# A change to a kernel

A Trainium2 kernel in Tile. Each change is traced through the code before it is run; then its result is given, and at the end why.

## The inputs

From the reference program:

~~~python
D_MODEL = 1024
BATCH = 1
SEQ = 1024
DEPTH = 1
N_HEADS = 8
N_KV_HEADS = 2
HEAD_DIM = 64
WINDOW = 128
BLOCK = 128
ATTN_Q = N_HEADS * HEAD_DIM
ATTN_KV = N_KV_HEADS * HEAD_DIM
N_BUCKETS = 32
MAX_EXACT = N_BUCKETS // 2
MAX_DISTANCE = 128
GM_WIDTH = 512
GM_GROUPS = 4
GM_GROUP_DIM = GM_WIDTH // GM_GROUPS
GM_CHUNK = 128
IN_WIDTH = ATTN_Q + 2 * ATTN_KV + 2 * GM_WIDTH + 2 * D_MODEL
N_GROUPS = 4
EXPERTS_PER_GROUP = 8
N_EXPERTS = N_GROUPS * EXPERTS_PER_GROUP
TOP_K = 2
D_EXPERT = 512
MOE_BLOCK = 128
EPS = 1e-6
NEG = -1e30
kernel_name = 'hybrid_swa_gmlp_hmoe_adaln'
_drawn_inputs = setup_inputs
def setup_inputs(seed: int = 0) -> dict:
    key = jax.random.key(seed)
    ks = jax.random.split(key, 26)
    def nrm(k, shape, scale):
        return jax.random.normal(k, shape, jnp.float32) * scale
    L = DEPTH
    return {
        'x': nrm(ks[0], (BATCH, SEQ, D_MODEL), 1.0),
        'c': nrm(ks[1], (BATCH, D_MODEL), 1.0),
        'positions': jnp.broadcast_to(jnp.arange(SEQ, dtype=jnp.int32), (BATCH, SEQ)),
        'rel_bias': nrm(ks[2], (N_BUCKETS, N_HEADS), 0.5),
        'w_ada': nrm(ks[3], (L, D_MODEL, 6 * D_MODEL), D_MODEL ** -0.5),
        'b_ada': nrm(ks[4], (L, 6 * D_MODEL), 0.02),
        'norm1_g': 1.0 + nrm(ks[5], (L, D_MODEL), 0.02),
        'w_in': nrm(ks[6], (L, D_MODEL, IN_WIDTH), D_MODEL ** -0.5),
        'sinks': nrm(ks[7], (L, N_HEADS), 0.5),
        'gm_ln_g': 1.0 + nrm(ks[8], (L, GM_WIDTH), 0.02),
        'gm_ln_b': nrm(ks[9], (L, GM_WIDTH), 0.02),
        'gm_w_s': nrm(ks[10], (L, GM_GROUPS, GM_CHUNK, GM_CHUNK), GM_CHUNK ** -0.5),
        'gm_b_s': 1.0 + nrm(ks[11], (L, GM_GROUPS, GM_CHUNK), 0.02),
        'p_a': nrm(ks[12], (L, ATTN_Q, D_MODEL), ATTN_Q ** -0.5),
        'p_b': nrm(ks[13], (L, GM_WIDTH, D_MODEL), GM_WIDTH ** -0.5),
        'w_o': nrm(ks[14], (L, D_MODEL, D_MODEL), D_MODEL ** -0.5),
        'norm2_g': 1.0 + nrm(ks[15], (L, D_MODEL), 0.02),
        'w_router_g': nrm(ks[16], (L, D_MODEL, N_GROUPS), D_MODEL ** -0.5),
        'b_router_g': nrm(ks[17], (L, N_GROUPS), 0.01),
        'w_router_e': nrm(ks[18], (L, D_MODEL, N_EXPERTS), D_MODEL ** -0.5),
        'b_router_e': nrm(ks[19], (L, N_EXPERTS), 0.01),
        'w_gate': nrm(ks[20], (L, N_EXPERTS, D_MODEL, D_EXPERT), D_MODEL ** -0.5),
        'w_up': nrm(ks[21], (L, N_EXPERTS, D_MODEL, D_EXPERT), D_MODEL ** -0.5),
        'w_down': nrm(ks[22], (L, N_EXPERTS, D_EXPERT, D_MODEL), D_EXPERT ** -0.5),
        'final_g': 1.0 + nrm(ks[23], (D_MODEL,), 0.02),
    }
def setup_inputs(seed=0):
    import zlib
    import numpy as np
    out = dict(_drawn_inputs(seed))
    spreads = {}
    factors = {'sinks': 37.422,
     'gm_ln_g': 54.196,
     'gm_ln_b': 47.918,
     'gm_b_s': 33.557,
     'b_router_g': 52.989,
     'b_router_e': 23.293,
     'final_g': 25.107,
     'rel_bias': 4.708,
     'norm2_g': 7.633}
    for name, (base, spread) in spreads.items():
        noise = np.random.default_rng([zlib.crc32(name.encode()), seed]).standard_normal(out[name].shape)
        drawn = base * np.exp(spread * noise) if base else spread * noise
        out[name] = jnp.asarray(drawn.astype(out[name].dtype))
    for name, factor in factors.items():
        out[name] = (out[name] * factor).astype(out[name].dtype)
    return out
~~~

## The kernel

This version passes the check below. Parts that the changes do not touch are left out, as marked.

~~~python
import math
from contextlib import ExitStack
import numpy as np
import concourse.bass as bass
import concourse.tile as tile
from concourse import mybir
from concourse.bass import ds
from concourse._compat import with_exitstack
F32 = mybir.dt.float32
F32R = mybir.dt.float32r
BF16 = mybir.dt.bfloat16
I32 = mybir.dt.int32
U32 = mybir.dt.uint32
AF = mybir.ActivationFunctionType
OP = mybir.AluOpType
AX = mybir.AxisListType
P = 128
D = 1024
T = 1024
HT = 512
NEG = -1e30
EPS = 1e-6
# ... lines 23 to 33 stand in the diff
    n = np.maximum(np.asarray(n), 0)
    nf = np.maximum(n, 1).astype(np.float32)
    large = 16 + (np.log(nf / np.float32(16)) / np.float32(math.log(8.0)) * np.float32(16)).astype(np.int32)
    return np.where(n < 16, n, np.minimum(large, 31))
BUCKETS = _bucket(np.arange(129))
THRESHOLDS = [int(np.argmax(BUCKETS >= i)) for i in range(1, 32)]
class Ring:
    def __init__(self, bufs):
        self.bufs, self.items, self.tiles, self.issued = bufs, [], {}, 0
    def add(self, load):
        self.items.append(load)
        return len(self.items) - 1
    def upto(self, n):
        while self.issued <= min(n, len(self.items) - 1):
# ... lines 48 to 52 left out
class Jobs:
# ... lines 54 to 58 left out
    def hook(self, i, fn):
        self.jobs[i][2].append(fn)
# ... lines 61 to 72 left out
def block_kernel(ctx: ExitStack, tc: tile.TileContext, x, c, positions, rel_bias, w_ada, b_ada,
# ... lines 74 to 79 left out
    PE, DVE, ACT, POOL, SP = nc.tensor, nc.vector, nc.scalar, nc.gpsimd, nc.sync
    def f(ap):
        return ap.bitcast(F32)
    keep = ctx.enter_context(tc.tile_pool(name="keep", bufs=1))
    big = ctx.enter_context(tc.tile_pool(name="big", bufs=7))
# ... lines 85 to 87 left out
    def nm(s):
        uid[0] += 1
        return f"{s}_{uid[0]}"
    def bigt(shape, dt=F32):
        return big.tile([P] + shape, dt, name=nm("big"), tag="big")
    def bank(shape=(512,)):
        return psum.tile([P] + list(shape), F32, name=nm("ps"), tag="ps")
# ... lines 95 to 97 left out
        PE.matmul(ps, lh, rh, start=start, stop=False)
        PE.matmul(ps, lh, rl, start=False, stop=False)
        PE.matmul(ps, ll, rh, start=False, stop=stop)
    biasd = dram.tile([9, P * 3072], F32, name="biasd")
    zd = dram.tile([2 * T, D], F32, name="zd")
    h2d = dram.tile([T, D], F32, name="h2d")
    jp = keep.tile([P, P], I32, name="jp")
    POOL.iota(jp, pattern=[[1, P]], base=0, channel_multiplier=-1)
    ident = keep.tile([P, P], F32, name="ident")
    DVE.tensor_scalar(ident, jp, 0.0, None, op0=OP.is_equal)
# ... lines 108 to 112 left out
    rc = keep.tile([P, 8, 2, 2], I32, name="rc")
    iota_c = keep.tile([P, 4], I32, name="iota_c")
# ... lines 115 to 127 left out
    NT = NE + len(more)
    tok_s = keep.tile([P, 4], I32, name="tok_s")
    ord_i = keep.tile([1, NE], I32, name="ord_i")
    ovf_i = keep.tile([1, NO], I32, name="ovf_i")
    tot_i = keep.tile([1, 1], I32, name="tot_i")
# ... lines 133 to 142 left out
    blk = keep.tile([P, 4, NT], F32, name="blk")
    prow_i = keep.tile([P, 2], I32, name="prow_i")
# ... lines 145 to 151 left out
    for g in range(4):
        for r in range(7):
            for b, n in enumerate(PLAN[g][r]):
                at = NE + more.index((g, r)) if b else 4 + 7 * g + r
                col = slice(at, at + 1)
# ... lines 157 to 161 left out
    def rsqrt(pool, v, n, scale):
        t = pool.tile([P, 3, n], F32, name=nm("rsq"), tag="rsq")
        y, a, h = t[:, 0], t[:, 1], t[:, 2]
        DVE.tensor_scalar(a, v, scale, EPS, op0=OP.mult, op1=OP.add)
        DVE.tensor_scalar(h, v, -0.5 * scale, -0.5 * EPS, op0=OP.mult, op1=OP.add)
        DVE.tensor_scalar(a.bitcast(I32), a.bitcast(I32), 1, None, op0=OP.arith_shift_right)
        DVE.tensor_scalar(y.bitcast(I32), a.bitcast(I32), -1.0, float(MAGIC), op0=OP.mult, op1=OP.add)
# ... lines 169 to 180 left out
    sm = p1.enter_context(tc.tile_pool(name="p1sm", bufs=2))
    tri_b = pc.tile([P, P], BF16, name="tri_b")
    DVE.tensor_scalar(tri_b, jp, 0.0, None, op0=OP.is_gt)
    ones_b = keep.tile([P, P], BF16, name="ones_b")
    DVE.memset(ones_b, 1.0)
    wide = sm.tile([P, 512], BF16, name="wide", tag="ht")
# ... lines 187 to 189 left out
    iota_i = keep.tile([P, P], I32, name="iota_i")
    POOL.iota(iota_i, pattern=[[1, P]], base=0, channel_multiplier=0)
    iota_u = pc.tile([P, NE], U32, name="iota_u")
    POOL.iota(iota_u, pattern=[[1, NE]], base=0, channel_multiplier=0)
    ebase = pc.tile([1, NE], BF16, name="ebase")
    DVE.tensor_scalar(ebase, iota_i[0:1, 0:NE], 1024.0, None, op0=OP.mult)
    raw_ada = {}
    def load_ada_q(i):
        t = bigt([8, 2, 256])
        for k0, k1 in ((0, 6), (6, 8)):
            for w, c0 in ((0, D), (1, 0)):
# ... lines 201 to 204 left out
    def load_x(h):
        t = bigt([4, D])
# ... lines 207 to 210 left out
    def acc_init(c0):
        a = sm.tile([P, 512], F32, name=nm("acc"), tag="acc", bufs=2)
# ... lines 213 to 238 left out
    pos2 = pc.tile([93, 2, 11], I32, name="pos2")
    rb = pc.tile([P, 32, 8], F32, name="rb")
    def first_loads():
        for a, b, row in ((0, 8, c), (8, 16, norm1_g), (16, 32, b_ada[:, 0:2 * D]), (32, 40, norm2_g),
                          (40, 44, gm_ln_g), (44, 48, gm_ln_b)):
            ACT.dma_start(c32[a:b], row.rearrange("o (k p) -> (o k) p", p=P))
# ... lines 245 to 265 left out
        DVE.tensor_scalar(cs, cs, 0.5, 0.5, op0=OP.mult, op1=OP.add)
# ... lines 267 to 283 left out
    def hi_lo_int(src, hi, lo, tmp):
        DVE.tensor_scalar(tmp, src, 16, None, op0=OP.arith_shift_right)
        DVE.tensor_copy(hi, tmp)
        DVE.tensor_scalar(tmp, src, 65535, None, op0=OP.bitwise_and)
        DVE.tensor_copy(lo, tmp)
    ph = pc.tile([93, 2, 2, 11], F32, name="ph")
    pti = pc.tile([93, 2, 11], I32, name="pti")
    pd = pc.tile([93, 2, 11], F32, name="pd")
    pok = pc.tile([93, 1], F32, name="pok")
    flag_i = pc.tile([1, 1], I32, name="flag_i")
    def pos_flag():
# ... lines 295 to 297 left out
        DVE.tensor_scalar(pd[:, 1], pd[:, 0], 1.0, None, op0=OP.is_equal)
# ... lines 299 to 302 left out
    def bias_general():
        posflag = nc.values_load(flag_i[0:1, 0:1], min_val=0, max_val=1)
        with tc.If(posflag > 0):
            ppad = dram.tile([1, 1152], I32, name="ppad")
# ... lines 307 to 314 left out
            with tc.For_i(0, 8, 1) as b:
                gA = bigt([16, 256])
                bt = gA[:, 0:8].rearrange("p a b -> p (a b)")
                kh, kl, dh, dl, wr, bk, tm = (gA[:, 8 + i] for i in range(7))
                gi_ = sm.tile([P, 512], I32, name="gi_", tag="ht")
                gj_ = sm.tile([P, 2], I32, name="gj_", tag="gj_")
                ki, kt, qi, qt = gi_[:, 0:256], gi_[:, 256:512], gj_[:, 0:1], gj_[:, 1:2]
                gq = sm.tile([P, 2], F32, name="gq", tag="gq")
# ... lines 323 to 336 left out
                DVE.scalar_tensor_tensor(wr, dh, -32768.0, wr, op0=OP.is_equal, op1=OP.mult)
# ... lines 338 to 342 left out
                for h in range(8):
                    o = bt[:, 256 * h:256 * h + 256]
                    DVE.tensor_copy(o, ngm)
                    for j in range(32):
                        DVE.tensor_scalar(tm, bk, float(j), rb[:, j, h:h + 1], op0=OP.is_equal, op1=OP.mult)
                        DVE.tensor_tensor(tm, tm, val, op=OP.mult)
                        DVE.tensor_tensor(o, o, tm, op=OP.add)
# ... lines 350 to 354 left out
    rowd = [dram.tile([1, D], F32, name=f"rowd{i}") for i in range(4)]
    RW = {}
    def rows_load(which):
        for i in which:
            tg = ("ra", "rb", "rc")[i]
            t = sm.tile([P, D], F32, name=nm(tg), tag=tg, bufs=1)
            SP.dma_start(t, bcast(rowd[i], D))
            RW[i] = t
    def w_pab(c0):
        def load():
            t = st_tile([8, 256])
            for i, w in enumerate((p_a, p_b)):
# ... lines 367 to 385 left out
        return DVE.tensor_tensor(lo, src, f(hi), op=OP.subtract)
    def split_piece(raw):
        hi = hl.tile([P] + list(raw.shape[1:]), F32R, name=nm("hi"), tag="hi")
# ... lines 389 to 391 left out
    R = {}
    hT, qT, KH, VV, UV, Y, M = {}, {}, {}, {}, {}, {}, {}
    def x_sq(h, i):
        if i == 0:
            R["ss", h] = sm.tile([P, 4], F32, name=nm("ss"), tag="ss")
        junk = xw.tile([P, D], F32, name=nm("junk"), tag="xw")
        ACT.activation(junk, xh[h][:, i], AF.Square, accum_out=R["ss", h][:, i:i + 1])
    def x_norm(h, i0, n):
        t = xh[h]
        ss = R["ss", h]
        rsqrt(sm, ss[:, i0:i0 + n], n, 1.0 / D)
        for j in range(i0, i0 + n):
            if j % 2:
                ACT.mul(t[:, j], t[:, j], ss[:, j:j + 1])
            else:
                DVE.tensor_scalar(t[:, j], t[:, j], ss[:, j:j + 1], None, op0=OP.mult)
# ... lines 408 to 411 left out
        ps = bank()
# ... lines 413 to 415 left out
    def hT_ev(h, k):
        ps = xps.pop((h, k))
        ht = sm.tile([P, HT], F32, name=nm("ht"), tag="ht")
        ACT.activation(ht, ps, AF.Identity, bias=sh1c[:, k:k + 1], scale=Gc[:, k:k + 1])
# ... lines 420 to 436 left out
    def ada_cols(i):
        raw, a = raw_ada.pop(i), R.pop(("acc", i))
        ps = bank((2, 2))
        s = slice(2 * i, 2 * i + 2)
        for w in range(2):
            for d in range(2):
                sl = slice(d * P, d * P + P)
                PE.matmul(ps[:, w, d:d + 1], raw[:, 0, w, sl], ones[:, 0:1], start=True, stop=False)
                PE.matmul(ps[:, w, d:d + 1], a[:, w, sl], ones[:, 0:1], start=False, stop=True)
# ... lines 446 to 497 left out
    def evac_kv(h):
        def ev(s, ps):
# ... lines 500 to 507 left out
            else:
                vt = sm.tile([P, HT], F32, name=nm("ht"), tag="ht")
# ... lines 510 to 513 left out
        ps = bank((4, P))
# ... lines 515 to 533 left out
    def attn_qk(h, b, g):
        s = xw.tile([P, 4, 256], F32, name=nm("s"), tag="xw")
        bt = A_.pop(("bias", h, b, g))
        m = sm.tile([P, 4, 4], F32, name=nm("m"), tag="m", bufs=3)
# ... lines 538 to 565 left out
    def attn_t(h, b, g):
        p = A_.pop(("p", h, b, g))
        r = []
        hi = sm.tile([P, 2, 512], F32R, name=nm("pth"), tag="ra", bufs=1)
        lo = sm.tile([P, 2, 512], F32R, name=nm("ptl"), tag="rb", bufs=1)
# ... lines 571 to 577 left out
    def attn_pv(h, b, g):
        r = A_.pop(("pt", h, b, g))
        ps = bank()
# ... lines 581 to 584 left out
        oc = sm.tile([64, 512], F32, name=nm("oc"), tag="oc", bufs=1)
        ACT.copy(oc, ps[64:128])
        o = sm.tile([P, 2, P], F32, name=nm("o"), tag="o", bufs=2)
        pv = ps[0:64].rearrange("p (a e n) -> p e a n", a=2, e=2)
        ov = oc.rearrange("p (a e n) -> p e a n", a=2, e=2)
        DVE.tensor_tensor(o[0:64], pv[:, 0], ov[:, 0], op=OP.add)
        DVE.tensor_tensor(o[64:128], pv[:, 1], ov[:, 1], op=OP.add)
# ... lines 592 to 601 left out
    def gv_jobs(h, pi, ri):
        banks = []
        for kk in range(0, 8, 2):
# ... lines 605 to 607 left out
            def mm(kk=kk, slot=slot):
# ... lines 609 to 611 left out
                for tt in range(4):
                    for q in range(2):
                        k = kk + q
                        sl = slice(tt * P, tt * P + P)
                        mm3(banks[tt][:, 0:256], hT[h][0][:, k, sl], hT[h][1][:, k, sl], hi[:, q], lo[:, q],
# ... lines 617 to 623 left out
    def gm_ln(h):
        v = UV[h][1]
        mv = sm.tile([P, 4, 2], F32, name=nm("mv"), tag="mv")
        rs = sm.tile([P, 4], F32, name=nm("rs"), tag="rs")
        for tt in range(4):
            bst = sm.tile([P, 6], F32, name=nm("bst"), tag="bst")
# ... lines 630 to 632 left out
        rsqrt(sm, rs, 4, 1.0)
# ... lines 634 to 637 left out
        ps = bank((4, P))
# ... lines 639 to 642 left out
    def gm_sv(h, g):
        u, v = UV[h]
        bsr = R["bs"]
        ps = bank((4, P))
        for tt in range(4):
            PE.matmul(ps[:, tt], v[:, tt, g * P:g * P + P], wsT[:, g], start=True, stop=True)
        t = sm.tile([P, 4, P], F32, name=nm("ht"), tag="ht")
# ... lines 650 to 665 left out
    def pab_jobs(h, dp, ri):
# ... lines 667 to 688 left out
        def evb():
            for s in range(2):
# ... lines 691 to 693 left out
                for i, m in enumerate(M[h]):
# ... lines 695 to 706 left out
    cum = keep.tile([P, 2, NE], BF16, name="cum")
    X1 = {}
    def x1_part(t, n, ps):
        sl = slice(512 * n, 512 * n + 512)
        tm = sm.tile([P, 512], F32, name=nm("ht"), tag="ht")
        DVE.tensor_tensor(tm, ps, RW[0][:, sl], op=OP.mult)
        DVE.tensor_tensor(X1[t][:, sl], X1[t][:, sl], tm, op=OP.add)
        if n == 0:
            R["sq", t] = sm.tile([P, 2], F32, name=nm("sq"), tag="sq", bufs=4)
        ACT.activation(tm, X1[t][:, sl], AF.Square, accum_out=R["sq", t][:, n:n + 1])
    def r_setup():
        ps = bank()
# ... lines 719 to 721 left out
        DVE.tensor_tensor(wr, wr, g2c.unsqueeze(2).to_broadcast([P, 8, 40]), op=OP.mult)
# ... lines 723 to 725 left out
        ps = bank((4, P))
# ... lines 727 to 729 left out
    def r_pre(t, n):
        if n == 0:
            R["h", t] = xw.tile([P, D], F32, name=nm("h2"), tag="xw")
        sl = slice(512 * n, 512 * n + 512)
        POOL.tensor_tensor(R["h", t].rearrange("t (j p) -> t p j", j=8)[:, 64 * n:64 * n + 64],
                           X1[t][:, sl].rearrange("t (p j) -> t p j", j=8),
                           RW[2][:, sl].rearrange("t (p j) -> t p j", j=8), op=OP.mult)
    def r_sq(t):
        sq, ss = R.pop(("sq", t)), sm.tile([P, 1], F32, name=nm("rs"), tag="rs")
        DVE.tensor_tensor(ss, sq[:, 0:1], sq[:, 1:2], op=OP.add)
        rsqrt(sm, ss, 1, 1.0 / D)
        R["rs", t] = ss
    def r_logit(t):
        h2T = R.pop(("T", t))
        ps = bank()
        for k in range(8):
            PE.matmul(ps[:, 0:40], h2T[:, k], wr[:, k], start=(k == 0), stop=(k == 7))
        lg = sm.tile([P, 40], F32, name=nm("lg"), tag="lg")
        DVE.scalar_tensor_tensor(lg, ps[:, 0:40], R["rs", t], brt, op0=OP.mult, op1=OP.add)
        gm = sm.tile([P, 8], F32, name=nm("gm"), tag="gm")
        gi = sm.tile([P, 8], U32, name=nm("gi"), tag="gi")
        DVE.max(gm, lg[:, 0:8])
        DVE.max_index(gi, gm, lg[:, 0:8])
        pen = sm.tile([P, 4], F32, name=nm("pen"), tag="pen")
        DVE.tensor_tensor(pen, iota_u[:, 0:4], gi[:, 0:1].to_broadcast([P, 4]), op=OP.not_equal)
        le = sm.tile([P, 4, 8], F32, name=nm("le"), tag="le")
# ... lines 756 to 758 left out
        ei = sm.tile([P, 8], U32, name=nm("ei"), tag="ei")
        DVE.max(mx8[:, t], lef)
        DVE.max_index(ei, mx8[:, t], lef)
        oh = sm.tile([P, 2, NE], F32, name=nm("oh"), tag="oh")
        DVE.tensor_tensor(oh, iota_u.unsqueeze(1).to_broadcast([P, 2, NE]),
                          ei[:, 0:2].unsqueeze(2).to_broadcast([P, 2, NE]), op=OP.is_equal)
        Mb = sm.tile([P, NE], BF16, name=nm("Mb"), tag="Mb")
# ... lines 766 to 768 left out
    def r_rank(t):
        oh, Mb = R.pop(("oh", t))
        ps = bank()
        PE.matmul(ps[:, 0:NE], ones_b[0:1, :], ebase, start=True, stop=False)
        if t:
            PE.matmul(ps[:, 0:NE], ones_b, cum[:, t % 2], start=False, stop=False)
        PE.matmul(ps[:, 0:NE], tri_b, Mb, start=False, stop=True)
        sf = sm.tile([P, 2], F32, name=nm("sf"), tag="sf")
        jk = sm.tile([P, 2, NE], F32, name=nm("jk"), tag="jk")
        for k in range(2):
            DVE.scalar_tensor_tensor(jk[:, k], ps[:, 0:NE], 1.0, oh[:, k], op0=OP.mult, op1=OP.mult,
                                     accum_out=sf[:, k:k + 1])
        si = sm.tile([P, 2], I32, name=nm("si"), tag="si")
        DVE.tensor_copy(si, sf)
        DVE.tensor_scalar(rc[:, t, 0], si, 127, None, op0=OP.bitwise_and)
        DVE.tensor_scalar(rc[:, t, 1], si, 7, None, op0=OP.arith_shift_right)
        if t:
            DVE.tensor_tensor(cum[:, (t + 1) % 2], cum[:, t % 2], Mb, op=OP.add)
        else:
            DVE.tensor_copy(cum[:, 1], Mb)
    def r_store(t):
        h2, x1, ss = R.pop(("h", t)), X1[t], R["rs", t]
        rows = slice(t * P, t * P + P)
        hv = h2.rearrange("t (j p) -> t j p", j=8)
        DVE.scalar_tensor_tensor(hv, hv, ss, RW[1].rearrange("t (p j) -> t j p", j=8), op0=OP.mult, op1=OP.add)
# ... lines 794 to 800 stand in the diff
    def one_hots(eng, pool, t, cols, n):
        A = ranks(eng, pool, t, iota_i)
        C = pool.tile([P, 2, n], F32, name=nm("tC"), tag="tC")
        eng.tensor_tensor(C, cols.unsqueeze(1).to_broadcast([P, 2, n]),
                          rc[:, t, 1].unsqueeze(2).to_broadcast([P, 2, n]), op=OP.is_equal)
        return A, C
    def to_ids(pool, ids, ps, n):
        tk = pool.tile([P, n], F32, name=nm("tk"), tag="tk")
        DVE.tensor_scalar(tk, ps, 0.0, float(4 * T + 1), op0=OP.is_equal, op1=OP.mult)
        return DVE.scalar_tensor_tensor(ids, ps, -1.0, tk, op0=OP.add, op1=OP.add)
    def tab_tok(t):
        if t == 0:
            R["tab"] = bank()
        ps = R["tab"][:, 0:4]
        A, C = one_hots(DVE, sm, t, iota_c, 4)
        DVE.tensor_tensor(C, C, tid1[:, t:t + 1].unsqueeze(1).to_broadcast([P, 2, 4]), op=OP.mult)
        for k in range(2):
            PE.matmul(ps, A[:, k], C[:, k], start=(t == 0 and k == 0), stop=(t == 7 and k == 1))
        if t == 7:
            R["ids"] = to_ids(sm, tok_s, ps, 4)
# ... lines 821 to 826 left out
    def gm_weights():
        ws = R["ws"]
        msk = sm.tile([P, P], F32, name="msk", tag="acc", bufs=2)
        DVE.tensor_scalar(msk, jp, 0.0, None, op0=OP.is_le)
        DVE.tensor_tensor(ws, ws, msk.unsqueeze(1).to_broadcast([P, 4, P]), op=OP.mult)
    def gm_trans():
        ws = R["ws"]
        ps = bank((4, P))
# ... lines 835 to 927 left out
    def later_chunk(c0):
# ... lines 929 to 939 left out
        def mm():
# ... lines 941 to 944 left out
            w, o = divmod(c0, D)
# ... lines 946 to 955 left out
            sl = slice(o, o + 512)
            row = sm.tile([1, 512], F32, name=nm("ht"), tag="ht")
            if w == 2:
                SP.dma_start(row, norm2_g[:, sl])
                DVE.scalar_tensor_tensor(row, ps[0:1], 1.0, row, op0=OP.add, op1=OP.mult)
            else:
                DVE.tensor_copy(row, ps[0:1])
            POOL.dma_start(rowd[w][:, sl], row)
        return [split_a, split_b, (split_c, mm)]
    def half(h):
# ... lines 966 to 968 left out
        first = len(jobs.jobs)
        ada = [2 * D + 512 * i for i in range(4)] if h == 0 else [5 * D, 5 * D + 512]
        for pi in range(2):
            j = gv_jobs(h, pi, ring.add(w_full(1280 + 256 * pi)))
            if pi == 0:
                jobs.hook(first, R["v"])
# ... lines 975 to 995 left out
        span = ja - first - 1
# ... lines 997 to 1006 left out
        for x_, kind, u in sorted(ev, reverse=True):
            pos = first + 1 + int(x_ * span / (n + 1.6))
            jobs.jobs[pos][2].insert(0, lambda kind=kind, u=u: step(kind, u))
    def wo_stream(h):
        def xl():
            t = bigt([4, D])
# ... lines 1013 to 1017 left out
        for n in range(2):
            banks = []
            for kh in range(2):
                if kh == 0:
                    a, b, m = later_chunk(4 * D + 512 * n)
# ... lines 1023 to 1067 left out
    for t in range(4):
        both = lambda fn: lambda t: (fn(t, 0), fn(t, 1))
        for d, fn in ((0, both(r_pre)), (0, r_sq), (0, both(r_tr)), (1, r_store), (2, r_logit), (4, r_rank)):
            jobs.hook(q0 + 2 * t + d, lambda fn=fn, t=t: fn(t))
    jobs.hook(q0 + 6, lambda: (uv_alloc(1), y_alloc(1)))
    def x1_load():
        t = bigt([4, D])
# ... lines 1075 to 1078 left out
    def wo_pass(n, tiles, skew=0):
        banks, slots, js = {}, [{} for _ in range(8)], []
# ... lines 1081 to 1109 left out
        jobs.hook(js[j], lambda i=i: (r_pre(i, 0), r_tr(i, 0)))
    for i, at in ((4, (1, 2, 4, 5, 7)), (5, (2, 3, 5, 6, 8))):
        for j, fn in zip(at, (lambda t: r_tr(t, 1), r_logit, r_rank, tab_tok, r_store)):
            jobs.hook(w2[j], lambda fn=fn, i=i: fn(i))
    for fn in (lambda t: r_tr(t, 1), r_store, r_logit, r_rank, tab_tok):
        for i in (6, 7):
            jobs.hook(w2[-1], lambda fn=fn, i=i: fn(i))
    for t in range(4):
        jobs.hook(w0[1 + t], lambda t=t: tab_tok(t))
    for i, j in enumerate((w0[0], w0[3], w0[6], w1[3], w2[0])):
        jobs.hook(j, lambda i=i: ring2.upto(i))
    ring2 = Ring(7)
    jobs2 = Jobs(2)
# ... lines 1123 to 1128 left out
    for i in range(7):
        for g in range(4):
            r = TURNS[g][i]
            blocks = [slot(g, r)] + [NE + j for j, x_ in enumerate(more) if x_ == (g, r)]
# ... lines 1133 to 1137 left out
    def expert_reg(c, eng):
        if (c, eng) not in regs:
            regs[c, eng] = eng.value_load(ord_i[0:1, c:c + 1], min_val=0, max_val=NE - 1)
# ... lines 1141 to 1145 left out
    def w2_load(c, w, down, parts=1, eng=SP):
        def load():
            t = bigt([4, D] if down else [8, FE])
            th = t.rearrange("p (h j) n -> p h (j n)", h=2 if down else 1)
            if late:
                src = parts_of(w[8 * c], down)
                for i in range(2):
                    if late["stage"] == 0 and i == 1:
                        gather(flat[0])
                    with tc.issue_after(R["gather" if late["stage"] or i else "h2d"].ins):
                        at = (slice(None), i) if down else (slice(None), 0, slice(i * 4 * HT, (i + 1) * 4 * HT))
                        POOL.dma_start(th[at], src[at])
# ... lines 1158 to 1163 left out
            if parts == 1:
                eng.dma_start(th, src)
            else:
                n = th.shape[2] * 2 // parts
# ... lines 1168 to 1173 left out
    def parts(i):
        return P // rows_of.get(i, P)
    def in_parts(ap, q):
        return ap if q == 1 else ap.rearrange("t (h n) -> (t h) n", h=q)
    def fetch(t, src, idx, q=1):
        return POOL.indirect_dma_start(out=t[:, 0:D // q], out_offset=None, in_=in_parts(src, q),
                                       in_offset=bass.IndirectOffsetOnAxis(ap=idx, axis=0),
                                       bounds_check=src.shape[0] * q - 1, oob_is_err=False)
    def put(dst, idx, t, q=1, **kw):
        return POOL.indirect_dma_start(out=in_parts(dst, q), out_offset=bass.IndirectOffsetOnAxis(ap=idx, axis=0),
                                       in_=t[:, 0:D // q], in_offset=None, bounds_check=dst.shape[0] * q - 1,
                                       oob_is_err=False, **kw)
    def gather(i, idx=None):
        t = wk.tile([P, D], F32, name=nm("xg"), tag="xg")
        R["gather"] = fetch(t, h2d, IDX[i][0] if idx is None else idx, parts(i))
        XG[i] = t
    Z, writes, reads = {}, [], []
    def z_get(i):
        z = wk.tile([P, D], F32, name=nm("z"), tag="z")
        g_ = fetch(z, zd, IDX[i][1], parts(i))
        for j, other in writes:
            if group[j] != group[i] or any(i in u and j in u for u in units):
                tc.declare_no_dep(g_.ins, other.ins, reason="a token's two experts are of one group")
        reads.append(g_)
        Z[i] = z
    def z_put(i, z):
        p_ = put(zd, IDX[i][2], z, parts(i))
        for j, other in writes:
            tc.declare_no_dep(p_.ins, other.ins, reason="a token has one first expert")
        for other in reads:
            tc.declare_no_dep(p_.ins, other.ins, reason="the second expert reads after the first has written")
        writes.append((i, p_))
    outs = []
    def o_put(i, y):
        p_ = put(out, IDX[i][3], y, parts(i))
        for other in outs:
            tc.declare_no_dep(p_.ins, other.ins, reason="a token has one second expert")
        outs.append(p_)
    def x_t(i):
        xg = XG.pop(i)
        q = parts(i)
        xg = xg[:, 0:D // q].rearrange("t (j p) -> t j p", j=8 // q)
# ... lines 1216 to 1224 left out
        hi = wk.tile([P, 8, P], F32R, name=nm("xTh"), tag="xTh")
# ... lines 1226 to 1233 left out
        hi = h2p.tile([P] + list(raw.shape[1:]), F32R, name=nm("hi"), tag="hi")
# ... lines 1235 to 1237 left out
    def gu_jobs(cs_, key, ri):
        js = []
        whole = any(rows_of[c] == P for c in cs_)
        for kk in range(0, 8, 2):
# ... lines 1242 to 1245 left out
            def mm(kk=kk, slot=slot):
                raw = ring2.get(ri)
                for c in cs_:
# ... lines 1249 to 1259 left out
            js.append(jobs2.add(split if whole else None, mm))
        return js
    def side(c, ps, xt, i, w, inner, start, stop):
        n, q = rows_of[c], parts(c)
# ... lines 1264 to 1269 left out
    def d_mm(cs_, kk, raw, hi=None, lo=None):
        for c in cs_:
# ... lines 1272 to 1280 left out
            for n in range(2):
                sl = slice(512 * n, 512 * n + 512)
                mm3(PS[c, "d"][n], ah[:, kk], al[:, kk], hi[:, sl], lo[:, sl], kk == 0, kk == 3)
    def d_jobs(cs_, ri):
        whole = any(rows_of[c] == P for c in cs_)
        for kk in range(4):
# ... lines 1287 to 1289 left out
            def mm(kk=kk, slot=slot):
                d_mm(cs_, kk, ring2.get(ri), *slot.get("p", ()))
            j = jobs2.add(split if whole else None, mm)
        return j
    def silu(i):
        n = FE // parts(i)
        s = wk.tile([P, FE], F32, name=nm("sl"), tag="sl")[:, 0:n]
# ... lines 1297 to 1301 left out
    def a_t(i):
        s = R.pop(("s", i))
        q = parts(i)
# ... lines 1305 to 1314 left out
        ps = bank((4, P))
        for k in range(4):
            PE.transpose(ps[:, k], s[:, k // 2, k % 2], ident)
        hi = wk.tile([P, 4, P], F32R, name=nm("aTh"), tag="aTh")
# ... lines 1319 to 1321 left out
    def y_part(i, w):
        q = parts(i)
        y = (bigt([D]) if i == "x" else wk.tile([P, D], F32, name=nm("y"), tag="y", bufs=YB))[:, 0:D // q]
        ps = PS.pop((i, "d"))
        for n, b in enumerate(ps if q == 1 else [ps]):
            if q == 2:
                for e in range(2):
                    pt = slice(64 * e, 64 * e + 64)
                    DVE.scalar_tensor_tensor(y[pt], b[pt], w[pt], G2[1][pt, HT * e:HT * e + HT], op0=OP.mult, op1=OP.mult)
                continue
            sl = slice(HT * n, min(HT * n + HT, D // q))
            DVE.scalar_tensor_tensor(y[:, sl], b[:, 0:sl.stop - sl.start], w, G2[q][:, sl], op0=OP.mult, op1=OP.mult)
        return y
    def y_out(i):
        q = parts(i)
# ... lines 1337 to 1351 stand in the diff
            for e in range(2):
                pt = slice(64 * e, 64 * e + 64)
                DVE.scalar_tensor_tensor(y[pt], z[pt], ss[pt], FG[1][pt, HT * e:HT * e + HT], op0=OP.mult, op1=OP.mult)
            return
        DVE.scalar_tensor_tensor(y, z, ss, FG[q], op0=OP.mult, op1=OP.mult)
    def each(fn, cs_):
        for c in cs_:
            fn(c)
    def ahead(i):
        def fn():
            if i + 1 < len(flat):
                x_t(flat[i + 1])
            if i + 2 < len(flat):
                gather(flat[i + 2])
        return fn
    i = 0
    for u, cs_ in enumerate(units):
        jg = gu_jobs(cs_, "g", ring2.add(w2_load(cs_[0], w_gate, False)))
        jobs2.hook(jg[-1], lambda cs_=cs_: each(silu, cs_))
        jd = jg[-1]
        if u:
            pv = units[u - 1]
            jobs2.hook(jg[0], lambda pv=pv: each(a_t, pv))
            jd = d_jobs(pv, ring2.add(w2_load(pv[0], w_down, True)))
# ... lines 1376 to 1382 stand in the diff
            jobs2.hook(ju[-2], ahead(i + 1))
        i += len(cs_)
        if u + 1 < NE and len(units[u + 1]) == 2:
# ... lines 1386 to 1392 stand in the diff
    h2p = p2.enter_context(tc.tile_pool(name="p2hl", bufs=HB, reuse_waits="tile"))
# ... lines 1394 to 1403 stand in the diff
        IDX[c] = [rows_i[:, k, c:c + 1] for k in range(4)]
        if c < 4:
            IDX[c][0] = IDX[c][1] = tok_s[:, c:c + 1]
        WGT[c] = w_sb[:, c:c + 1]
    for tag in ("xg", "z"):
        for i in range(2):
            t = wk.tile([P, D], F32, name=nm(tag), tag=tag)
            ACT.copy(t, zcol.to_broadcast([P, D]))
    ring2.upto(5)
    late["stage"] = 0
    ring2.upto(6)
    late.clear()
    def combine_weights():
        pg = wk.tile([P, 8], F32, name="pg", bufs=1)
        e21 = wk.tile([P, 8], F32, name="e21", bufs=1)
        den = wk.tile([P, 8], F32, name="den", bufs=1)
        ACT.activation(lgs, lgs, AF.Exp)
        DVE.tensor_tensor(e21, mx8[:, :, 1], mx8[:, :, 0], op=OP.subtract)
        ACT.activation(e21, e21, AF.Exp)
        DVE.tensor_reduce(pg, lgs, axis=AX.X, op=OP.add)
        DVE.tensor_scalar(den, e21, 1.0, None, op0=OP.add)
        DVE.tensor_tensor(den, den, pg, op=OP.mult)
        DVE.reciprocal(wts[:, :, 0], den)
        DVE.tensor_tensor(wts[:, :, 1], wts[:, :, 0], e21, op=OP.mult)
    cols = wk.tile([P, NT], I32, name="cols", bufs=1)
    def row(n):
        return wk.tile([P, 4, n], F32, name=nm("ol"), bufs=1)
    def fl(ap):
# ... lines 1432 to 1441 stand in the diff
        DVE.tensor_tensor(b3, key.unsqueeze(2).to_broadcast([P, 4, 8, 8]), key.unsqueeze(3).to_broadcast([P, 4, 8, 8]),
                          op=OP.is_gt)
        DVE.tensor_reduce(r8, b3, axis=AX.X, op=OP.add)
        DVE.tensor_tensor(sel, fl(top).unsqueeze(1).to_broadcast([P, 4, 4]), top.to_broadcast([P, 4, 4]), op=OP.is_gt)
        DVE.tensor_reduce(rank, sel, axis=AX.X, op=OP.add)
        DVE.tensor_tensor(sel, gid.unsqueeze(2).to_broadcast([P, 4, 4]),
                          fl(rank).unsqueeze(1).to_broadcast([P, 4, 4]), op=OP.is_equal)
        DVE.tensor_tensor(b3, place.unsqueeze(1).unsqueeze(3).to_broadcast([P, 4, 8, 8]),
                          r8.unsqueeze(2).to_broadcast([P, 4, 8, 8]), op=OP.is_equal)
        DVE.tensor_tensor(b3, b3, eid.unsqueeze(2).to_broadcast([P, 4, 8, 8]), op=OP.mult)
        DVE.tensor_reduce(S, b3, axis=AX.X, op=OP.add)
        DVE.tensor_tensor(b4, sel.unsqueeze(2).to_broadcast([P, 4, 8, 4]),
                          S.rearrange("p g l -> p l g").unsqueeze(1).to_broadcast([P, 4, 8, 4]), op=OP.mult)
        DVE.tensor_reduce(E, b4, axis=AX.X, op=OP.add)
        oi = ord_i[:, 4:NE].rearrange("p (g r) -> p g r", g=4)
        DVE.tensor_copy(oi, E[0:1, :, 0:7])
        DVE.tensor_scalar(cols[:, 4:NE].rearrange("p (g r) -> p g r", g=4), E[:, :, 0:7], 8.0, None, op0=OP.mult)
        DVE.tensor_copy(cols[:, 0:4], iota_c)
        for j, (g, r) in enumerate(more):
            DVE.tensor_scalar(cols[:, NE + j:NE + j + 1], E[:, g, r:r + 1], 8.0, 1.0, op0=OP.mult, op1=OP.add)
        DVE.tensor_tensor(b4, rank.unsqueeze(3).to_broadcast([P, 4, 8, 4]),
                          gid.unsqueeze(1).unsqueeze(1).to_broadcast([P, 4, 8, 4]), op=OP.is_equal)
        DVE.tensor_tensor(b4, b4, room.rearrange("p g r -> p r g").unsqueeze(1).to_broadcast([P, 4, 8, 4]), op=OP.mult)
        DVE.tensor_reduce(at, b4, axis=AX.X, op=OP.add)
        DVE.tensor_tensor(b3, place.unsqueeze(1).unsqueeze(1).to_broadcast([P, 4, 8, 8]),
                          r8.unsqueeze(3).to_broadcast([P, 4, 8, 8]), op=OP.is_equal)
        DVE.tensor_tensor(b3, b3, at.unsqueeze(2).to_broadcast([P, 4, 8, 8]), op=OP.mult)
        DVE.tensor_reduce(cap, b3, axis=AX.X, op=OP.add)
    done_f = row(8)
    def left():
        pc_ = bank()
        PE.matmul(pc_[:, 0:NE], ones_b, cum[:, 0], start=True, stop=True)
        nbi = wk.tile([P, NE], I32, name="nbi", bufs=1)
        tot = wk.tile([1, 1], F32, name="tot", bufs=1)
        nb = fl(key)
        DVE.tensor_copy(nbi, fl(cap))
        DVE.tensor_scalar(nbi, nbi, 7, None, op0=OP.arith_shift_right)
        DVE.tensor_copy(fl(done_f), nbi)
        DVE.tensor_scalar(nbi, pc_[:, 0:NE], 127.0, None, op0=OP.add)
        DVE.tensor_scalar(nbi, nbi, 7, None, op0=OP.arith_shift_right)
        DVE.tensor_copy(nb, nbi)
        DVE.tensor_tensor(nb, nb, fl(done_f), op=OP.subtract)
        DVE.tensor_tensor(fl(cap), pc_[:, 0:NE], fl(cap), op=OP.is_gt)
        DVE.tensor_tensor(nb, nb, fl(cap), op=OP.mult)
        DVE.tensor_reduce(tot, nb[0:1], axis=AX.X, op=OP.add)
        DVE.tensor_copy(tot_i, tot)
# ... lines 1488 to 1494 stand in the diff
            return blk[:, k].unsqueeze(1).unsqueeze(1).to_broadcast([P, 8, 2, NT])
        DVE.tensor_tensor(e_, rc[:, :, 1].unsqueeze(3).to_broadcast([P, 8, 2, NT]),
                          cols.unsqueeze(1).unsqueeze(1).to_broadcast([P, 8, 2, NT]), op=OP.is_equal)
        DVE.tensor_tensor(w_, e_, const(0), op=OP.mult)
        DVE.tensor_reduce(pos, w_, axis=AX.X, op=OP.add)
        DVE.tensor_tensor(w_, e_, const(1), op=OP.mult)
        DVE.tensor_reduce(inm, w_, axis=AX.X, op=OP.add)
        DVE.tensor_tensor(inm, inm, rc[:, :, 0], op=OP.is_gt)
        DVE.tensor_tensor(pay[:, :, 1], inm[:, :, 0], inm[:, :, 1], op=OP.mult)
        DVE.tensor_tensor(pos[:, :, 0], pos[:, :, 0], pos[:, :, 1], op=OP.is_gt)
        DVE.tensor_tensor(pay[:, :, 0], pos[:, :, 0], pay[:, :, 1], op=OP.mult)
        DVE.tensor_tensor(pay[:, :, 1], pay[:, :, 1], pay[:, :, 0], op=OP.subtract)
        to_pay()
    def to_pay():
        DVE.scalar_tensor_tensor(pay, pay, float(2 * T), tid1.unsqueeze(2).to_broadcast([P, 8, 2]), op0=OP.mult,
                                 op1=OP.add)
    def table(t, cols, n):
        if t == 0:
            R["rest"] = bank()
        ps = R["rest"][:, 0:2 * n]
        A, C = one_hots(DVE, wk, t, cols, n)
        V = wk.tile([P, 2, 2, n], F32, name=nm("tV"), tag="tV")
        POOL.tensor_tensor(V[:, :, 0], C, wts[:, t].unsqueeze(2).to_broadcast([P, 2, n]), op=OP.mult)
        POOL.tensor_tensor(V[:, :, 1], C, pay[:, t].unsqueeze(2).to_broadcast([P, 2, n]), op=OP.mult)
        for k in range(2):
            PE.matmul(ps, A[:, k], V[:, k].rearrange("p a b -> p (a b)"), start=(t == 0 and k == 0),
                      stop=(t == 7 and k == 1))
        return ps.rearrange("p (a n) -> p a n", a=2)
    def decode(v, n):
        tok = wk.tile([P, n], F32, name=nm("tk"), tag="tk")
        DVE.tensor_scalar(tok, v, 0.0, float(4 * T), op0=OP.is_equal, op1=OP.mult)
        DVE.scalar_tensor_tensor(tok, v, -1.0, tok, op0=OP.add, op1=OP.add)
        DVE.tensor_scalar(v, v, 1.5 * T, None, op0=OP.is_gt)
# ... lines 1528 to 1540 stand in the diff
            seg = sorted(R["seg", n])
            while seg:
                e = 1
                while e < len(seg) and seg[e] == seg[0] + e:
                    e += 1
                sl = slice(seg[0], seg[0] + e)
                DVE.tensor_copy(tv[:, :, sl], pf[:, :, sl])
                seg = seg[e:]
        DVE.tensor_copy(w_sb, tv[:, 0])
        sec, q, part = tv[:, 1], blk[:, 2], blk[:, 3]
        tok = decode(sec, NT)
        DVE.tensor_tensor(tok, tok, q, op=OP.mult)
        DVE.tensor_tensor(tok, tok, part, op=OP.add)
        DVE.tensor_copy(rows_i[:, 0], tok)
        DVE.tensor_tensor(sec, sec, q, op=OP.mult)
        DVE.scalar_tensor_tensor(rows_i[:, 1], sec, float(T), tok, op0=OP.mult, op1=OP.add)
        DVE.scalar_tensor_tensor(tm, q, float(T), tok, op0=OP.mult, op1=OP.add)
        DVE.scalar_tensor_tensor(rows_i[:, 2], sec, float(4 * T), tm, op0=OP.mult, op1=OP.add)
        DVE.tensor_tensor(sec, q, sec, op=OP.subtract)
# ... lines 1560 to 1562 left out
    def spread(dst):
        for n in range(2):
            sl, ps = slice(512 * n, 512 * n + 512), bank()
            PE.matmul(ps, ones[0:1, :], dst[1][0:1, sl], start=True, stop=True)
            ACT.copy(dst[1][:, sl], ps)
        for q in (4,):
            n = P // q
            for e in range(q):
                POOL.tensor_copy(dst[q][n * e:n * e + n], dst[1][n * e:n * e + n, D // q * e:D // q * e + D // q])
    low = wk.tile([P, 2], F32, name="low", bufs=1)
    R["low"] = low
    DVE.tensor_scalar(low[:, 0:1], prow, 63.5, None, op0=OP.is_lt)
    DVE.tensor_scalar(low[:, 1:2], prow, 31.5, None, op0=OP.is_lt)
    DVE.tensor_scalar(rows_i[:, 2, 0:4], tok_s, float(T), None, op0=OP.add)
    SP.dma_start(G2[1][0:1], rowd[3])
    ACT.dma_start(FG[1][0:1], final_g.rearrange("(o n) -> o n", o=1))
    jobs2.hook(2, lambda: spread(G2))
    jobs2.hook(3, combine_weights)
    jobs2.hook(4, visits)
    jobs2.hook(5, lambda: spread(FG))
    for t in range(8):
        jobs2.hook(7 + t, lambda t=t: table(t, cols, NT))
    jobs2.hook(14, rows_table)
    jobs2.hook(100, left)
# ... lines 1587 to 1593 stand in the diff
            DVE.tensor_tensor(other[:, d:], cums[:, d:], cums[:, 0:NE - d], op=OP.add)
            cums, other = other, cums
        oe = wk.tile([P, 4], F32, name="oe", bufs=1)
        DVE.tensor_scalar(other, cums, prow, None, op0=OP.is_le)
        DVE.tensor_reduce(oe[:, 0:1], other, axis=AX.X, op=OP.add)
        DVE.tensor_tensor(other, other, cums, op=OP.mult)
        DVE.tensor_reduce(oe[:, 1:2], other, axis=AX.X, op=OP.max)
        DVE.scalar_tensor_tensor(oe[:, 2:3], oe[:, 0:1], 8.0, prow, op0=OP.mult, op1=OP.add)
        DVE.tensor_tensor(oe[:, 2:3], oe[:, 2:3], oe[:, 1:2], op=OP.subtract)
        DVE.scalar_tensor_tensor(other, fl(eid), oe[:, 0:1], fl(done_f), op0=OP.is_equal, op1=OP.mult,
                                 accum_out=oe[:, 3:4])
        DVE.tensor_tensor(oe[:, 2:3], oe[:, 2:3], oe[:, 3:4], op=OP.add)
        DVE.tensor_scalar(oe[:, 0:1], oe[:, 0:1], float(NE - 1), None, op0=OP.min)
        povf = bank()
# ... lines 1608 to 1612 left out
        ov_i = wk.tile([P, 2, NO], I32, name="ov_i", bufs=1)
# ... lines 1614 to 1617 left out
        DVE.tensor_tensor(pay, pay, off, op=OP.mult)
        DVE.tensor_tensor(wts, wts, off, op=OP.mult)
# ... lines 1620 to 1627 left out
        with tc.For_i(0, nover, 1) as s:
            er = SP.value_load(ovf_i[0:1, ds(s, 1)], min_val=0, max_val=NE - 1)
            ia = wk.tile([P, 2], I32, name="ia", bufs=1)
# ... lines 1631 to 1635 left out
            for w, down in ((w_gate, False), (w_up, False), (w_down, True)):
                t = bigt([4, D] if down else [8, FE])
# ... lines 1638 to 1654 left out
            ah, al = AT[X]
            for kk in range(4):
                wh, wl = split2(raws[2][:, kk])
                for n in range(2):
                    sl = slice(512 * n, 512 * n + 512)
                    mm3(PS[X, "d"][n], ah[:, kk], al[:, kk], wh[:, sl], wl[:, sl], kk == 0, kk == 3)
            put(zd, ia[:, 1:2], y_part(X, wa), compute_op=OP.add)
        fin = wk.tile([P, 3, 8], F32, name="fin", bufs=1)
        fin_i = wk.tile([P, 2, 8], I32, name="fin_i", bufs=1)
        DVE.tensor_tensor(fin[:, 1], inm[:, :, 0], inm[:, :, 1], op=OP.mult)
        DVE.tensor_tensor(fin[:, 0], inm[:, :, 0], inm[:, :, 1], op=OP.max)
        DVE.tensor_scalar(fin[:, 2], tid1, -1.0, None, op0=OP.add)
        DVE.scalar_tensor_tensor(fin_i[:, 0], fin[:, 0], float(T), fin[:, 2], op0=OP.mult, op1=OP.add)
        DVE.scalar_tensor_tensor(fin_i[:, 1], fin[:, 1], float(4 * T), fin[:, 2], op0=OP.mult, op1=OP.add)
# ... lines 1669 to 1675 stand in the diff
        'gm_w_s', 'gm_b_s', 'p_a', 'p_b', 'w_o', 'norm2_g', 'w_router_g', 'b_router_g', 'w_router_e',
        'b_router_e', 'w_gate', 'w_up', 'w_down', 'final_g']
_OUTS = [((1, T, D), 'float32')]
def build(inputs):
    import concourse.bacc as _bacc
    nc = _bacc.Bacc("TRN2", target_bir_lowering=False, num_devices=1)
    arrays, args = {}, []
    for name in _INS:
        a = np.ascontiguousarray(inputs[name])
        arrays[f"in_{name}_dram"] = a
        args.append(nc.dram_tensor(f"in_{name}_dram", a.shape, mybir.dt.from_np(a.dtype), kind="ExternalInput").ap())
    for i, (shape, dtype) in enumerate(_OUTS):
        dt = mybir.dt.from_np(np.dtype(dtype))
        args.append(nc.dram_tensor(f"out_{i}_dram", shape, dt, kind="ExternalOutput").ap())
# ... lines 1690 to 1697 left out
~~~

## The check

Each version is built for the chip and then run in the instruction-level simulator with its race detector on. The run must end, and the outputs must be finite and agree with the reference within bounds. A version can fail by a data race, a semaphore race, a deadlock, NaN or inf, wrong values, a read of memory that it has not written, or a refusal by the build. The simulator fills memory that was never written with NaN and refuses most reads of bytes that still belong to an earlier tile. Tile gives a tile its slot at its first write; tiles of one tag take their slots in the order in which the code first writes them, while other ready work may be reordered; a deadlock over slots is found when the kernel is built. The race detector takes semaphore waits and drains, with what follows from them, as order. Queue order serves between TensorE's matmuls and transposes, except in the row-tile case below; on another engine it does not order a compute instruction's write after an earlier compute instruction's read, whatever the distance. It also counts as data races, when nothing orders them, two engines on one PSUM bank and 32-partition quadrant, reads included; two matmuls from different row tiles of one tiling mode into one bank and quadrant; and two Pool instructions in which different Q7 cores both read or both write the same 16 partitions, the cores being counted from each operand's start partition. A wait on an engine's compute instruction covers its earlier compute instructions. Most reads of SBUF or PSUM bytes last written under another tensor's name are refused, padding included.

## Change 1, to the kernel above

~~~diff
--- before.py
+++ after.py
@@ -23,11 +23,11 @@
 NE = 32
 FE = 512
 NO = 32
-YB, HB = 1, 3
+YB, HB = 2, 3
 PLAN = (((128, 128), (128,), (128,), (128,), (128,), (64,), (64,)),
         ((128, 64), (128,), (128,), (64,), (64,), (32,), (32,)),
-        ((128,), (128,), (64,), (64,), (32,), (32,), (32,)),
-        ((128,), (128,), (64,), (64,), (64,), (64,), (32,)))
+        ((128,), (128,), (64,), (64,), (64,), (64,), (32,)),
+        ((128,), (128,), (64,), (64,), (32,), (32,), (32,)))
 TURNS = ((5, 1, 0, 2, 6, 3, 4), (1, 3, 4, 0, 5, 2, 6), (2, 0, 3, 4, 1, 5, 6), (0, 2, 3, 4, 1, 5, 6))
 MAGIC = 0x5F3759DF
 def _bucket(n):
@@ -794,7 +794,10 @@
         R["h2d"] = POOL.dma_start(h2d[rows, :], h2)
         POOL.dma_start(zd[rows, :], x1)
     def ranks(eng, pool, t, iota):
-        A = pool.tile([P, 2, P], F32, name=nm("tA"), tag="tA")
+        if pool is sm:
+            A = pool.tile([P, 2, P], F32, name=nm("tA"), tag="tA")
+        else:
+            A = pool.tile([P, D], F32, name=nm("y"), tag="y", bufs=YB)[:, 0:2 * P].rearrange("p (k r) -> p k r", k=2)
         eng.tensor_tensor(A, iota.unsqueeze(1).to_broadcast([P, 2, P]),
                           rc[:, t, 0].unsqueeze(2).to_broadcast([P, 2, P]), op=OP.is_equal)
         return A
@@ -1337,15 +1340,24 @@
         y, z = y_part(i, WGT[i]), Z.pop(i)[:, 0:D // q]
         (POOL if q == 1 else DVE).tensor_tensor(z, z, y, op=OP.add)
         z_put(i, z)
+        R["yz", i] = y, z
+    def y_sq(i):
         if i >= 4:
-            norm(z, y, q)
-            o_put(i, y)
-    def norm(z, y, q):
+            R["ss", i] = n_sq(*R["yz", i])
+    def y_norm(i):
+        if i >= 4:
+            n_out(*R["yz", i], R["ss", i], parts(i))
+    def y_put(i):
+        if i >= 4:
+            o_put(i, R["yz", i][0])
+    def n_sq(y, z):
         ss = wk.tile([P, 1], F32, name=nm("ss"), tag="ss")
         ACT.activation(y, z, AF.Square, accum_out=ss)
+        return ss
+    def n_out(y, z, ss, q):
         if q > 1:
             ps = bank()
-            PE.matmul(ps[:, 0:1], fold[:, q // 4], ss, start=True, stop=True)
+            PE.matmul(ps[:, 0:1], fold[q // 4], ss, start=True, stop=True)
             DVE.tensor_copy(ss, ps[:, 0:1])
         rsqrt(wk, ss, 1, 1.0 / D)
         if q == 2:
@@ -1376,7 +1388,11 @@
             jobs2.hook(jd, lambda pv=pv: each(y_out, pv))
         ju = gu_jobs(cs_, "u", ring2.add(w2_load(cs_[0], w_up, False)))
         jobs2.hook(ju[-1], lambda cs_=cs_: each(mul, cs_))
-        jobs2.hook(ju[1], lambda cs_=cs_: each(z_get, cs_))
+        if u:
+            for k, fn in enumerate((y_sq, y_norm, y_put)):
+                jobs2.hook(ju[k], lambda fn=fn, pv=pv: each(fn, pv))
+        for b, c_ in enumerate(cs_):
+            jobs2.hook(ju[2] if u and b + len(pv) > 1 else jg[2], lambda c_=c_: z_get(c_))
         if len(cs_) == 1:
             jobs2.hook(jd, ahead(i))
         else:
@@ -1386,7 +1402,8 @@
             jobs2.hook(ju[-2], ahead(i))
     jobs2.hook(ju[-1], lambda cs_=cs_: each(a_t, cs_))
     jd = d_jobs(cs_, ring2.add(w2_load(cs_[0], w_down, True, 4)))
-    jobs2.hook(jd, lambda cs_=cs_: each(y_out, cs_))
+    for fn in (y_out, y_sq, y_norm, y_put):
+        jobs2.hook(jd, lambda fn=fn, cs_=cs_: each(fn, cs_))
     jobs.run()
     p1.close()
     p2 = ExitStack()
@@ -1394,10 +1411,10 @@
     wk = p2.enter_context(tc.tile_pool(name="p2wk", bufs=2, reuse_waits="tile"))
     G2 = {q: wk.tile([P, D // q], F32, name=f"g2_{q}", bufs=1) for q in (1, 4)}
     FG = {q: wk.tile([P, D // q], F32, name=f"fg_{q}", bufs=1) for q in (1, 4)}
-    fold = wk.tile([P, 2, P], F32, name="fold", bufs=1)
-    for j, n in ((0, 64), (1, 32)):
-        DVE.tensor_scalar(fold[:, j].bitcast(I32), jp, n - 1, None, op0=OP.bitwise_and)
-        DVE.tensor_scalar(fold[:, j], fold[:, j].bitcast(I32), 0.0, None, op0=OP.is_equal)
+    fold = [jp.bitcast(F32), wk.tile([P, P], F32, name="fold", bufs=1)]
+    for t, n in ((fold[1], 32), (fold[0], 64)):
+        DVE.tensor_scalar(t.bitcast(I32), jp, n - 1, None, op0=OP.bitwise_and)
+        DVE.tensor_scalar(t, t.bitcast(I32), 0.0, None, op0=OP.is_equal)
     rows_i = wk.tile([P, 4, NT], I32, name="rows_i", bufs=1)
     w_sb = wk.tile([P, NT], F32, name="w_sb", bufs=1)
     for c in flat:
@@ -1432,10 +1449,12 @@
         return ap.rearrange("p a b c -> p (a b c)" if len(ap.shape) == 4 else "p a b -> p (a b)")
     key, cap = row(8), row(8)
     def order_list():
+        b3_ = wk.tile([P, FE], F32, name=nm("sl"), tag="sl")
         pc_ = bank()
         PE.matmul(pc_[:, 0:NE], ones_b, cum[:, 0], start=True, stop=True)
-        E, S, top, rank, sel, at, r8 = row(8), row(8), row(1), row(1), row(4), row(8), row(8)
-        b3 = wk.tile([P, FE], F32, name=nm("sl"), tag="sl")[:, 0:256].rearrange("p (a b c) -> p a b c", a=4, b=8)
+        top, rank, sel = row(1), row(1), row(4)
+        E, S, at, r8 = (b3_[:, 256 + 32 * k:288 + 32 * k].rearrange("p (a b) -> p a b", a=4) for k in range(4))
+        b3 = b3_[:, 0:256].rearrange("p (a b c) -> p a b c", a=4, b=8)
         b4 = wk.tile([P, FE], F32, name=nm("sl"), tag="sl")[:, 0:128].rearrange("p (a b c) -> p a b c", a=4, b=8)
         DVE.scalar_tensor_tensor(fl(key), pc_[:, 0:NE], 32.0, fl(tie), op0=OP.mult, op1=OP.add)
         DVE.tensor_reduce(top, key, axis=AX.X, op=OP.max)
@@ -1488,7 +1507,7 @@
     inm = wk.tile([P, 8, 2], F32, name="inm", bufs=1)
     pay = wk.tile([P, 8, 2], F32, name="pay", bufs=1)
     def visits():
-        e_, w_ = (wk.tile([P, D], F32, name=nm("z"), tag="z")[:, 0:16 * NT].rearrange("p (t k c) -> p t k c", t=8, k=2)
+        e_, w_ = (wk.tile([P, D], F32, name=nm("y"), tag="y", bufs=YB)[:, 0:16 * NT].rearrange("p (t k c) -> p t k c", t=8, k=2)
                   for _ in range(2))
         pos = wk.tile([P, 8, 2], F32, name="pos", bufs=1)
         def const(k):
@@ -1528,13 +1547,14 @@
         DVE.scalar_tensor_tensor(tok, v, -2.0 * T, tok, op0=OP.mult, op1=OP.add)
         return tok
     def rows_table():
-        ps, tv = R["rest"][:, 0:2 * NT].rearrange("p (a n) -> p a n", a=2), wk.tile([P, 2, NT], F32, name="tv", bufs=1)
-        first, tm = wk.tile([P, 2, NT], F32, name="first", bufs=1), wk.tile([P, NT], F32, name="tm", bufs=1)
+        ps = R["rest"][:, 0:2 * NT].rearrange("p (a n) -> p a n", a=2)
+        tmp = wk.tile([P, D], F32, name=nm("y"), tag="y", bufs=YB)[:, 0:5 * NT].rearrange("p (a n) -> p a n", a=5)
+        tv, first, tm = tmp[:, 0:2], tmp[:, 2:4], tmp[:, 4]
         DVE.tensor_copy(tv, ps)
         for j, n in ((0, 64), (1, 32)):
             pf = bank()[:, 0:2 * NT].rearrange("p (a n) -> p a n", a=2)
             DVE.tensor_scalar(first, tv, R["low"][:, j:j + 1], None, op0=OP.mult)
-            PE.matmul(pf, fold[:, j], first, start=True, stop=True)
+            PE.matmul(pf, fold[j], first, start=True, stop=True)
             for c in flat:
                 if rows_of[c] == n:
                     R.setdefault(("seg", n), []).append(c)
@@ -1587,7 +1607,8 @@
     jobs2.run()
     nover = nc.values_load(tot_i[0:1, 0:1], min_val=0, max_val=NO - 1)
     with tc.If(nover > 0):
-        cums, other = wk.tile([P, NE], F32, name="cums", bufs=1), wk.tile([P, NE], F32, name="other", bufs=1)
+        tmp = wk.tile([P, FE], F32, name=nm("sl"), tag="sl")
+        cums, other = tmp[:, 0:NE], tmp[:, NE:2 * NE]
         DVE.tensor_copy(cums, fl(key))
         for d in (1, 2, 4, 8, 16):
             DVE.tensor_copy(other[:, 0:d], cums[:, 0:d])
@@ -1669,7 +1690,7 @@
         for t in range(8):
             z, y = bigt([D]), bigt([D])
             fetch(z, zd, fin_i[:, 0, t:t + 1])
-            norm(z, y, 1)
+            n_out(y, z, n_sq(y, z), 1)
             put(out, fin_i[:, 1, t:t + 1], y)
     p2.close()
 _INS = ['x', 'c', 'positions', 'rel_bias', 'w_ada', 'b_ada', 'norm1_g', 'w_in', 'sinks', 'gm_ln_g', 'gm_ln_b',
~~~

### Trace

1. Hunks in order.
   - `YB` 1 to 2: tag "y" gets a second 4096-byte slot. PLAN rows 2 and 3 swap sizes.
   - `ranks`: the wk one-hot moves from tag "tA" to "y".
   - `y_out`: split into `y_out`, `y_sq`, `y_norm`, `y_put`, with `R["yz", i]` and `R["ss", i]` between them. `fold` becomes a list.
   - Hooks: square, norm and put move to `ju[0..2]` of the next unit. `z_get` moves to `jg[2]` or `ju[2]`. The last unit chains all four.
   - `fold[0]` is `jp` itself, overwritten; `fold[1]` is a [P,P] tile.
   - `order_list`: E, S, at, r8 become columns of an "sl" tile.
   - `visits`: e_, w_ move from "z" to "y".
   - `rows_table`: tv, first, tm become slices of a "y" tile.
   - Overflow branch: cums and other go into an "sl" tile. The final loop uses `n_sq` and `n_out`.

2. Space. `more` holds two blocks before and after (row 0 of groups 0 and 1), so NT = 32 + 2 = 34.
   - Added: 4096 bytes for "y".
   - Removed, with slots rounded up to 32 bytes: tA 2 x 1024 = 2048, half of fold 512, four rows 4 x 128 = 512, tv and first 2 x 288, tm 160, cums and other 256. The sum is 4064.
   - Growth is about 32 bytes. The pool total rests on unprinted lines and cannot be formed.

3. PLAN. Are any lookups broken? The lengths stay 7 and the sizes stay in {128, 64, 32}. `G2` and `FG` have keys 1 and 4; q = 2 takes the `[1]` tile by halves in both `y_part` and `n_out`. Capacity changes feed `blk` and `room`, and `left` counts what remains for the overflow loop. Results do not depend on which block serves a row.

4. `fold`. Does the in-place write spoil a reader? The loop takes `fold[1]` first: `DVE.tensor_scalar(t.bitcast(I32), jp, n - 1, ...)` reads jp intact with n = 32. Then t is jp with n = 64, an elementwise write onto the same bytes, and the next line turns it into 0.0/1.0 as F32. Negative j-p masks correctly in two's complement. The printed readers of jp (`ident`, `tri_b`, `msk`) come before or within `jobs.run()`, which precedes this code. Index: `fold[q // 4]` gives 0 for q = 2 (64) and 1 for q = 4 (32); `rows_table` uses (0, 64), (1, 32). These agree.

5. Tag "y" shapes and order. `visits` needs 16 x 34 = 544 of 1024 columns, the one-hot 256, `rows_table` 5 x 34 = 170. First writes run: job 4 e_ and w_ (both slots), jobs 7 to 14 one tile each, job 14 `tmp`, job 15 the first `y_part`. Each of the early tiles is finished inside its own function (A by its two matmuls), so every slot returns. In `rows_table`, tv is written whole by `tensor_copy(tv, ps)`, first by its `tensor_scalar`, and tm before the `rows_i[:, 2]` line reads it. All "y" calls pass `bufs=YB`.

6. y, z and ss lifetimes. Unit 0 has jobs 0-3 (g) and 4-7 (u). Unit 1 has g 8-11, d 12-15, u 16-19.
   - y of a unit lives from `jd` to `ju[2]` of the same outer turn. The next `y_part` is a whole turn later, and a pair takes two slots, so no allocation waits on a later instruction.
   - z with two slots: unit 0 at job 2, unit 1 at job 10, unit 2 at job 22, by which time z of unit 0 was freed at job 15. For i >= 4, z is last read by `y_norm` at `ju[1]`. A pair after a single unit: b = 0 gives 0 + 1 > 1 false, so `jg[2]`; b = 1 gives `ju[2]`, after `ju[1]`. Anything after a pair: `ju[2]`. At most two are live.
   - ss: two live for a pair, within the wk pool's default of two; `y_norm` consumes both before the next turn.
   - `n_out(*R["yz", i], R["ss", i], parts(i))` matches `(y, z, ss, q)`; the overflow call matches too.

7. PSUM at the moved norm. `n_out` takes a bank for q > 1 at `ju[1]`. `y_out` at `jd` has already read out the down-projection banks and `silu` the gate banks, so only the up banks need be open. The bank is filled and copied out at once.

8. "sl" in `order_list`: b3_ and b4 take both slots. Columns 0-255 are b3, and 256-383 are E, S, at, r8, disjoint. E is copied to `ord_i` and `cols`, and at is folded into `cap`, inside the function. The overflow tile's cums is written in full before the first shift; `other` is written in two parts that cover 0 to 31. Both are used before the expert loop.

9. DRAM order of zd. `z_get` of unit u now comes before `z_put` of unit u-1 in code, and `z_put` declares no dependency on earlier reads. Can unit u read row T + tok that unit u-1 writes? Only a token with both experts in those units would meet that, and a token's two experts are of one group. The loop `for i in range(7): for g in range(4)` makes neighbours differ in g, the wrap 3 to 0 included. Unit u-2 wrote a turn earlier, and its dependency stays.

10. One seam remains. Slots 0 to 3 take fixed columns `iota_c`, while later slots go by `rank`, the data's order of groups. If the fourth fixed slot's expert lies in the group ranked first, unit 4 would gather at `jg[2]` rows that unit 3 puts only at `jd`. No edge separates the two. The lines that assign `group` and `iota_c`, and the drawn ranking, are not printed, so this stays possible and is not shown.

11. Engines and operands. Squares remain on ACT and adds on POOL or DVE over SBUF; the matmul operands are F32 SBUF. The indirect DMAs stay on POOL, and the Trainium skill's DMA page gives indirect transfers to GPSIMD. That page also says that a DMA reading what an earlier one wrote needs a semaphore wait; the same-group edge still supplies one for every unit but the adjacent one of step 10.

12. Weighing. Slots, shapes, indices and aliases close. The riskiest new access is the earlier `z_get`, closed for ranked units by the group rotation and left open only at the seam between units 3 and 4. The space growth of some 32 bytes is a lesser risk. The forecast is a pass, with an unordered zd read as the likeliest way to fail.

Verdict before the run: it passes the check (chance of passing: 68 in 100).

### Result

The version passed the check.

## Why change 1 passed

A near version deadlocked:

~~~text
DeadlockException: Deadlock detected!
Tile z_1199_7575 (needed by I-7578, InstTensorTensor from kernel.py::1517) is waiting for a slot of tag 'z' of pool 'p2wk' (bufs=2); all of that tag's slots are held by z_1184_7506, z_1198_7574.
Tile y_1224_7680 (needed by I-7681, InstTensorTensor from kernel.py::801) is waiting for a slot of tag 'y' of pool 'p2wk' (bufs=2); all of that tag's slots are held by y_1210_7632, y_1219_7661.
Tile tC_1225_7682 (needed by I-7683, InstTensorTensor from kernel.py::807) is waiting for a slot of tag 'tC' of pool 'p2wk' (bufs=2); all of that tag's slots are held by tC_1211_7634, tC_1220_7663.
[cut]
~~~

From that version to this one:

~~~diff
--- before.py
+++ after.py
@@ -1508,5 +1508,5 @@
     pay = wk.tile([P, 8, 2], F32, name="pay", bufs=1)
     def visits():
-        e_, w_ = (wk.tile([P, D], F32, name=nm("z"), tag="z")[:, 0:16 * NT].rearrange("p (t k c) -> p t k c", t=8, k=2)
+        e_, w_ = (wk.tile([P, D], F32, name=nm("y"), tag="y", bufs=YB)[:, 0:16 * NT].rearrange("p (t k c) -> p t k c", t=8, k=2)
                   for _ in range(2))
         pos = wk.tile([P, 8, 2], F32, name="pos", bufs=1)
~~~

The easiest place to break is tag "z", which has two slots. The change moves the first unit's `z_get` from `ju[1]` (job 5) to `jg[2]` (job 2), ahead of `jobs2.hook(4, visits)`. That z stays live until the unit's `y_out` at job 15.

In the near version `visits` still took two "z" tiles. The message shows z_1199 waiting while z_1184 and z_1198 hold both slots. They are `w_`, the first unit's z and `e_`: the two consecutive names are the pair, and line 1517 of the message, counted from the hunk's line 1508, is `DVE.tensor_tensor(w_, e_, const(0), op=OP.mult)`. `e_` is read together with `w_`, so it cannot be freed. z_1184 is freed only after `y_part` with `WGT[i]`, that is `w_sb`, which comes through `table`, whose matmuls also read the products with the `pay` that `visits` computes. The wait closes on itself. The stalled y_1224 and tC_1225 are likely later one-hots, held behind matmuls that need `pay`.

Tag "y" with `YB` = 2 is empty at job 4; its one-hots start at job 7 and `y_part` at job 15. Before the change, `z_get` at job 5 followed `visits` at job 4, which protected the old code. The deciding rule, slots held until their tile's last access, is not spelled out in the message or the stated slot rule, but it fits both.

On a chip. No chip run of this version is shown, and a pass in the simulator leaves that open.

The trace in hindsight. The forecast was right. Step 5 closed the "y" side with the job order 4, 7 to 14, 15. Step 6 put unit 0's z at job 2, but no step set that against `visits` at job 4, so the reason for the move out of "z" was missed.

Two claims about dependencies are false. Step 9, "its dependency stays": in the rotation unit u-2 is of another group, and `group[j] != group[i]` leads to `declare_no_dep`. Step 11, "supplies one for every unit but the adjacent one": an edge stays only for same-group writes outside a shared unit. Both are harmless in the rotation, since a token's experts are of one group. The opening of step 9 also holds only for the first block after a single-block unit; the other gathers run at `ju[2]`, after the `z_put` at `jd`.

Steps 4 and 7 lean on left-out lines. The pass settles the space doubt of step 2, and step 10's seam for this run only.

To carry over. When a change moves an allocation earlier in a tag with few slots, list every other taker of that tag between the new and the old place. Check whether the moved tile's last reader depends on one of them.
